# A change to a kernel

A Trainium2 kernel in Tile. Each change is traced through the code before it is run; then its result is given, and at the end why.

## The inputs

From the reference program:

~~~python
D_MODEL = 1024
BATCH = 1
SEQ = 128
DEPTH = 1
DEC_BATCH = 1
DEC_SEQ = 512
PAST_LEN = 128
GRID_W = 64
N_HEADS = 16
N_KV_HEADS = 4
HEAD_DIM = 64
ATT_WIDTH = N_HEADS * HEAD_DIM
KV_WIDTH = N_KV_HEADS * HEAD_DIM
CONV_WIDTH = D_MODEL
CONV_K = 3
D_FF = 2816
Q_BLOCK = 128
ROPE_THETA = 10000.0
AXIS_DIM = HEAD_DIM // 2
N_ADA = 6
EPS = 1e-6
IN_SPLITS = (ATT_WIDTH, KV_WIDTH, KV_WIDTH, CONV_WIDTH, CONV_WIDTH, CONV_WIDTH, D_MODEL, D_MODEL)
IN_WIDTH = 3 * CONV_WIDTH + ATT_WIDTH + 2 * KV_WIDTH + 2 * D_MODEL
kernel_name = "hybrid_diffusion_prefix_gqa_shortconv_step"
_drawn_inputs = setup_inputs
def setup_inputs(seed: int = 0) -> dict:
    key = jax.random.key(seed)
    ks = jax.random.split(key, 24)
    f32 = jnp.float32
    nrm = lambda k, shape, s: (jax.random.normal(k, shape, f32) * s)
    gain = lambda k, shape: 1.0 + 0.05 * jax.random.normal(k, shape, f32)
    return {
        "x_prompt": nrm(ks[0], (BATCH, SEQ, D_MODEL), 1.0),
        "x_sample": nrm(ks[1], (DEC_BATCH, DEC_SEQ, D_MODEL), 1.0),
        "cache_k": nrm(ks[2], (DEC_BATCH, DEPTH, PAST_LEN, N_KV_HEADS, HEAD_DIM), 1.0),
        "cache_v": nrm(ks[3], (DEC_BATCH, DEPTH, PAST_LEN, N_KV_HEADS, HEAD_DIM), 1.0),
        "c": nrm(ks[4], (DEC_BATCH, D_MODEL), 1.0),
        "c_ctx": nrm(ks[5], (D_MODEL,), 1.0),
        "w_ada": nrm(ks[6], (DEPTH, D_MODEL, N_ADA * D_MODEL), 0.5 * D_MODEL ** -0.5),
        "b_ada": nrm(ks[7], (DEPTH, N_ADA * D_MODEL), 0.01),
        "g_pre1": gain(ks[8], (DEPTH, D_MODEL)),
        "g_post1": gain(ks[9], (DEPTH, D_MODEL)),
        "g_pre2": gain(ks[10], (DEPTH, D_MODEL)),
        "g_post2": gain(ks[11], (DEPTH, D_MODEL)),
        "w_in": nrm(ks[12], (DEPTH, D_MODEL, IN_WIDTH), D_MODEL ** -0.5),
        "q_norm": gain(ks[13], (DEPTH, HEAD_DIM)),
        "k_norm": gain(ks[14], (DEPTH, HEAD_DIM)),
        "w_att_out": nrm(ks[15], (DEPTH, ATT_WIDTH, D_MODEL), ATT_WIDTH ** -0.5),
        "conv_w": nrm(ks[16], (DEPTH, CONV_K, CONV_WIDTH), CONV_K ** -0.5),
        "w_conv_out": nrm(ks[17], (DEPTH, CONV_WIDTH, D_MODEL), CONV_WIDTH ** -0.5),
        "w_o": nrm(ks[18], (DEPTH, D_MODEL, D_MODEL), D_MODEL ** -0.5),
        "w_up": nrm(ks[19], (DEPTH, D_MODEL, 2 * D_FF), D_MODEL ** -0.5),
        "conv_ffn": nrm(ks[20], (DEPTH, CONV_K, 2 * D_FF), CONV_K ** -0.5),
        "w_down": nrm(ks[21], (DEPTH, D_FF, D_MODEL), D_FF ** -0.5),
    }
def setup_inputs(seed=0):
    import zlib
    import numpy as np
    out = dict(_drawn_inputs(seed))
    spreads = {}
    factors = {'cache_k': 8.0,
     'cache_v': 8.0,
     'b_ada': 3.529,
     'g_post1': 3.463,
     'g_pre2': 2.903,
     'g_post2': 3.943,
     'q_norm': 8.0}
    for name, (base, spread) in spreads.items():
        noise = np.random.default_rng([zlib.crc32(name.encode()), seed]).standard_normal(out[name].shape)
        drawn = base * np.exp(spread * noise) if base else spread * noise
        out[name] = __import__('jax').numpy.asarray(drawn.astype(out[name].dtype))
    for name, factor in factors.items():
        out[name] = (out[name] * factor).astype(out[name].dtype)
    return out
~~~

## The kernel

This version passes the check below. Parts that the changes do not touch are left out, as marked.

~~~python
import math
from contextlib import ExitStack
import numpy as np
import concourse.bass as bass
import concourse.tile as tile
from concourse import mybir
from concourse.masks import make_identity
from concourse._compat import with_exitstack
F32 = mybir.dt.float32
F32R = mybir.dt.float32r
AF = mybir.ActivationFunctionType
ALU = mybir.AluOpType
AX = mybir.AxisListType
D = 1024
KT = 8
NCTX = 128
NTOK = 640
NT = 5
HD = 64
NH = 16
NKV = 4
DFF = 2816
NJ = DFF // 128
NCOL = 644
HALF = NCOL // 2
NACT = NCOL - 2
NRING = 4
FLAG = 3
DLAG = 4
EPS = 1e-6
# ... lines 31 to 38 stand in the diff
KADD = 1
F_LOAD = 5
F_TAB = 6
XB = 4
# ... lines 43 to 49 stand in the diff
    t = np.arange(n)
    row = (t // gw).astype(np.float32)
    col = (t % gw).astype(np.float32)
    inv = np.power(np.float32(10000.0), -np.arange(0, axis, 2, dtype=np.float32) / np.float32(axis)).astype(np.float32)
    out = np.zeros((n, 2, 2, 2, axis // 2), np.float32)
    for a, pos in enumerate((row, col)):
        ang = (pos[:, None] * inv[None, :]).astype(np.float32)
        c, s = np.cos(ang), np.sin(ang)
        out[:, 0, a, 0] = c
        out[:, 0, a, 1] = c
        out[:, 1, a, 0] = -s
        out[:, 1, a, 1] = s
    return np.ascontiguousarray(out.reshape(4, 128, 2, HD).transpose(1, 0, 2, 3))
@with_exitstack
def trunk_layer(ctx, tc, x_prompt, x_sample, cache_k, cache_v, c, c_ctx, w_ada, b_ada, g_pre1, g_post1, g_pre2,
# ... lines 65 to 67 left out
    V, S, G, PE = nc.vector, nc.scalar, nc.gpsimd, nc.tensor
# ... lines 69 to 77 left out
    const = ctx.enter_context(tc.tile_pool(name="const", bufs=1))
    wp = ctx.enter_context(tc.tile_pool(name="wp", bufs=3))
    ra = ctx.enter_context(tc.tile_pool(name="ra", bufs=1))
# ... lines 81 to 84 left out
    psa = single.enter_context(tc.tile_pool(name="psa", bufs=2, side="right", space=bass.MemoryType.PSUM))
    cnt = [0]
    def nm(s):
        cnt[0] += 1
        return f"{s}_{cnt[0]}"
    def region(pool, tag, shape, dtype, name):
        return pool.tile([128] + shape, dtype, tag=tag, name=name)
    def ps2():
        return ps.tile([128, 1024], F32, tag="s2", name=nm("s2"), bufs=3)
    def ps1():
        return psa.tile([128, 512], F32, tag="s1", name=nm("s1"), bufs=2)
    units = [(w_in, f, 1, O_K, 512) for f in range(KT)]
# ... lines 97 to 103 stand in the diff
        def __init__(self, parts, n):
            self.parts, self.n = parts, n
        def at(self, k, c0=0, cols=None):
            a = k * self.n + c0
            return tuple(x[:, a:a + (self.n if cols is None else cols)] for x in self.parts)
    def split(raw):
        n = raw.shape[1]
        hi = wp.tile([128, 1024], F32R, tag="whi", name=nm("whi"), bufs=3)
        lo = wp.tile([128, 1024], F32R, tag="wlo", name=nm("wlo"), bufs=3)
        S.activation(hi[:, :n], raw, AF.Copy)
# ... lines 114 to 127 stand in the diff
    def next_unit():
        i = state["next"]
        state["next"] += 1
        fetch(i + 3)
        cut_upto(i + 2)
        return state["cut"][i]
    def mm3(out, ah, al, bh, bl, start, stop):
        PE.matmul(out, ah, bh, start=start, stop=False)
        PE.matmul(out, ah, bl, start=False, stop=False)
        PE.matmul(out, al, bh, start=False, stop=stop)
    def gemm_block(out, unit, xh, xl, blk):
        b0, b1 = BLKS[blk]
        for k in range(KT):
            wh, wl = unit.at(k)
            mm3(out[:, OFF + b0:OFF + b1], wh, wl, xh[:, k, b0:b1], xl[:, k, b0:b1], k == 0, k == KT - 1)
    def gemm(xh, xl):
        unit, out = next_unit(), ps2()
        for blk in range(2):
            gemm_block(out, unit, xh, xl, blk)
        return out[:, OFF:OFF + NTOK]
    ident = const.tile([128, 128], F32, name="ident")
    make_identity(nc, ident)
    sel = const.tile([128, 32], F32, name="sel")
# ... lines 151 to 158 stand in the diff
    mod = const.tile([128, 4, 2, KT], F32, name="mod")
    bct = dp.tile([64, 128], F32, name="bct")
    hd = dp.tile([NT, 128, D], F32, name="hd")
    actd = dp.tile([NJ, 128, NACT], F32, name="actd")
    UH = region(ra, "r0", [KT, NTOK], F32R, "UH")
    UL = region(ra, "r1", [KT, NTOK], F32R, "UL")
    def rstd_of(ssq, n, inv, pool):
        var = pool.tile([128, n], F32, tag=f"var{n}", name=nm("var"), bufs=NT)
        r = pool.tile([128, n], F32, tag=f"rstd{n}", name=nm("rstd"), bufs=NT)
        G.tensor_scalar(out=var, in0=ssq, scalar1=inv, scalar2=EPS, op0=ALU.mult, op1=ALU.add)
        G.tensor_tensor(out=r, in0=var, in1=mhalf[:, :n], op=ALU.pow)
# ... lines 170 to 204 stand in the diff
        mrow = pool.tile([64, 128], F32, tag="mrow", name=nm("mrow"), bufs=1)
        V.tensor_copy(mrow[0:m, :], pt[0:m, 0:128])
        nc.sync.dma_start(bct[i0 * 2 * KT:i0 * 2 * KT + m, :], mrow[0:m, :])
    atts = ExitStack()
    kvp_ = atts.enter_context(tc.tile_pool(name="kv", bufs=1))
    with tc.tile_pool(name="pro", bufs=2) as pro:
        warm = pro.tile([128, 1], F32, name="warm", bufs=1)
        S.activation(warm, mhalf[:, 0:1], AF.Silu)
        wps = ps1()
        for _ in range(WARM):
            PE.transpose(wps[:, 0:128], ident, ident)
        def load_rows(srcs, eng):
# ... lines 217 to 223 left out
        rows1 = load_rows((c[0:1, :], c_ctx.unsqueeze(0), b_ada.unsqueeze(0), g_pre1), nc.scalar)
        araws = {}
        def ada_loads(f):
            araws[f] = []
            for o in (D, 0):
                raw = pro.tile([128, 1024], F32, tag="araw", name=nm("araw"), bufs=4)
                ada_load(raw, o + f * 128)
                araws[f].append(raw)
        XT = region(ra, "r3", [NT, D], F32, "XT")
        for t in range(NT):
            nc.sync.dma_start(XT[:, t, :], xrows(t))
        ada_loads(0)
# ... lines 236 to 243 stand in the diff
                                op0=ALU.add)
        xT = region(ra, "r2", [KT, NTOK], F32, "xT")
        xns = []
        for t in range(NT):
            xt = XT[:, t, :]
            xn = pro.tile([128, D], F32, tag="xn", name=nm("xn"), bufs=XB)
            junk = pro.tile([128, D], F32, tag="junk", name=nm("junk"), bufs=1)
            ssq = pro.tile([128, 1], F32, tag="ssq", name=nm("ssq"), bufs=NT)
            S.activation(junk, xt, AF.Square, accum_out=ssq)
            r = rstd_of(ssq, 1, 1.0 / D, pro)
            V.tensor_scalar(out=xn, in0=xt, scalar1=r, scalar2=None, op0=ALU.mult)
            p = ps2()
            for k in range(KT):
                PE.transpose(p[:, k * 128:(k + 1) * 128], xn[:, k * 128:(k + 1) * 128], ident)
            src = p.rearrange("p (k c) -> p k c", c=128)
            dst = xT[:, :, t * 128:(t + 1) * 128]
# ... lines 260 to 288 left out
        def kv_mm(f, ts, unit):
            for t in ts:
                sl = slice(t * 128, (t + 1) * 128)
# ... lines 292 to 294 left out
        KH = kvp_.tile([128, NKV, NTOK], F32R, name="KH")
        KL = kvp_.tile([128, NKV, NTOK], F32R, name="KL")
        KCH = kvp_.tile([128, NKV, 128], F32R, name="KCH")
        KCL = kvp_.tile([128, NKV, 128], F32R, name="KCL")
        VV = kvp_.tile([128, 6, 256], F32, name="VV")
        def turn(x, idn):
# ... lines 301 to 304 left out
        def k_turn(t, kd):
            p = turn(kd, ident)
            c0 = 0 if t in (0, 5) else t * 128
# ... lines 308 to 311 left out
        for f in range(KT):
# ... lines 313 to 321 left out
            if f == F_LOAD:
# ... lines 323 to 330 left out
                both = [kvp_.tile([128, 9, HD], F32, name=x) for x in ("tabq", "tabk")]
                gains = [x[:, 8:9, :] for x in both]
                tabs = [x[:, 0:8, :].rearrange("p (t s) d -> p t s d", s=2) for x in both]
                for gain, src in zip(gains, (q_norm, k_norm)):
                    nc.sync.dma_start(gain[:, 0, :], src.broadcast_to((128, HD)))
            if f == F_TAB:
                V.tensor_scalar(out=gains[0], in0=gains[0], scalar1=HD ** -0.5, scalar2=None, op0=ALU.mult)
                for i in range(2):
                    for a in range(2):
                        V.tensor_tensor(out=tabs[i][:, :, 0, a * 32:a * 32 + 32], in0=rt[:, :, 0, a * 32:a * 32 + 32],
                                        in1=gains[i][:, :, a * 32:a * 32 + 32].broadcast_to((128, 4, 32)), op=ALU.mult)
                        for hf in range(2):
                            d0, s0 = a * 32 + hf * 16, a * 32 + (1 - hf) * 16
                            V.tensor_tensor(out=tabs[i][:, :, 1, d0:d0 + 16], in0=rt[:, :, 1, d0:d0 + 16],
                                            in1=gains[i][:, :, s0:s0 + 16].broadcast_to((128, 4, 16)), op=ALU.mult)
            if f == F_TAB:
                k_turn(5, ck)
                ptr = ps1()
                PE.transpose(ptr[:, 0:48], rows2, ident[0:48, 0:48])
                V.tensor_copy(feat[:, 72:120], ptr[:, 0:48])
                V.tensor_scalar(out=feat[:, F_POST1:F_POST2 + KT], in0=feat[:, F_POST1:F_POST2 + KT], scalar1=D ** 0.5, scalar2=None,
                                op0=ALU.mult)
    AH = region(ra, "r2", [KT, NTOK], F32R, "AH")
    AL = region(ra, "r3", [KT, NTOK], F32R, "AL")
# ... lines 355 to 391 stand in the diff
                PE.transpose(p[:, i * 128:(i + 1) * 128], qfs[g, t][:, 2 * i:2 * i + 2].rearrange("p h d -> p (h d)"), ident)
# ... lines 393 to 408 stand in the diff
            if t < 3:
                room = at.tile([128, 5, 256], F32, tag="PT", name=nm("room"), bufs=3)
                kf, tm = (room[:, i, :].rearrange("p (h d) -> p h d", d=HD) for i in range(2))
                kd = room[:, 2:4, :].rearrange("p a (b s d) -> p (a b) s d", s=2, d=HD)
            else:
                room = wide([128, 2, NKV, HD], "room")
                kf, tm = room[:, 0], room[:, 1]
                kd = wide([128, NKV, 2, HD], "room")
            rk = at.tile([128, 4], F32, tag="rk", name=nm("rk"), bufs=NT)
            rotated(kvp[t][:, 0:256], t, 1, kf, tm, rk)
            for h in range(NKV):
                S.activation(kd[:, h], kf[:, h:h + 1, :].broadcast_to((128, 2, HD)), AF.Copy, scale=rk[:, h:h + 1])
            if t == 0:
                nc.scalar.dma_start(new_v.rearrange("t h d -> t (h d)"), VV[:, 5, :])
                nc.scalar.dma_start(new_k, kd[:, :, 0, :])
            kds[t] = kd
        for t in range(NT + K_AHEAD):
            if t < NT:
                k_post(t)
            i = t - K_AHEAD
            if i < 0:
# ... lines 430 to 578 stand in the diff
            pools.append(ctx.enter_context(tc.tile_pool(name="pb", bufs=1, space=bass.MemoryType.PSUM)))
        return pools[i >= 2].tile([128, 512], F32, tag=f"b{i}", name=nm(f"b{i}"))
    cut, raws, pair, TT = {}, {}, {}, {}
    def hi_of(key, raw, to=None):
        n = raw.shape[1]
        if to is None:
            to = tuple(wp.tile([128, 1024], F32R, tag=x, name=nm(x), bufs=3)[:, :n] for x in ("whi", "wlo"))
        cut[key] = (raw, *to)
        S.activation(to[0], raw, AF.Copy)
    def lo_of(key):
        raw, hi, lo = cut[key]
        V.tensor_tensor(out=lo, in0=raw, in1=hi.bitcast(F32), op=ALU.subtract)
    def block(out, key, half, right, start, stop):
        _, hi, lo = cut[key]
# ... lines 593 to 605 left out
        V.tensor_tensor(out=dst, in0=pair[j][b], in1=pair.pop((j, tag)), op=ALU.add)
    def minus(out, a, b):
        V.tensor_tensor(out=out, in0=a, in1=b, op=ALU.subtract)
    def minus_both(out, a, b):
        V.scalar_tensor_tensor(out=out, in0=a, scalar=-1.0, in1=b, op0=ALU.mult, op1=ALU.subtract)
# ... lines 611 to 615 left out
    MS = WB[:, 2 * NTOK:2 * NTOK + 2048]
    ROWS = [WA[:, i * NTOK:(i + 1) * NTOK] for i in range(4)] + [WB[:, i * NTOK:(i + 1) * NTOK] for i in range(4)]
# ... lines 618 to 626 left out
    def whole(out, name):
        hi, lo = TT["m" + name]
        V.tensor_tensor(out=out, in0=hi.bitcast(F32), in1=lo.bitcast(F32), op=ALU.add)
    def right_of(name, x):
        hi, lo = TT["m" + name]
        S.activation(hi, x, AF.Copy)
        V.tensor_tensor(out=lo, in0=x, in1=hi.bitcast(F32), op=ALU.subtract)
# ... lines 634 to 639 left out
        for h, (b0, b1) in enumerate(BLKS):
# ... lines 641 to 653 left out
    def col_load(key, w, c0):
        raw = raws[key] = raw_tile()
# ... lines 656 to 662 left out
    def msums(m):
        a1, a2 = raws["m", m, 0], raws["m", m, 1]
        s1, s2, s3, s4 = (MS[:, i * 512:(i + 1) * 512] for i in range(4))
        def add(out, a, b):
            V.tensor_tensor(out=out, in0=a, in1=b, op=ALU.add)
        def both():
# ... lines 669 to 671 left out
    def mhi(m, part):
        src = {0: raws["m", m, 0], 1: MS[:, 0:1024], 2: MS[:, 1024:2048], 3: raws["m", m, 1][:, 512:1024]}[part]
# ... lines 674 to 677 left out
    def mix(m, extra):
# ... lines 679 to 681 left out
        def step(x):
# ... lines 683 to 685 left out
        def more(i):
# ... lines 687 to 755 left out
        for out, (b0, b1) in zip(outs, BLKS):
# ... lines 757 to 772 left out
        S.activation(x, x, AF.Sigmoid, scale=sign)
# ... lines 774 to 777 left out
    for m, (x, i) in enumerate(PAIRS):
# ... lines 779 to 781 left out
        before = PAIRS[m - 1] if m else (None, None)
        e, o = 2 * before[1] if m else 0, 2 * before[1] + 1 if m else 0
        if before[0] in ("GA", "GC"):
# ... lines 785 to 790 left out
        elif before[0] == "X":
            c0, c1, y0, y1 = ROWS[:4]
# ... lines 793 to 799 left out
        elif before[0] == "B":
            c0, c1, y0, y1, b0, b1 = ROWS[:6]
# ... lines 802 to 815 left out
    for j in range(KT):
# ... lines 817 to 824 left out
        _, hi, lo = cut["v", j]
        outs = plain_gemm(j + 2, hi, lo, BH, BL)
        sg = ROWS[j]
        for out, (b0, b1) in zip(outs, BLKS):
            times(sg[:, b0:b1], out, sg[:, b0:b1])
        V.tensor_tensor(out=sg, in0=sg, in1=MA[:, j, :], op=ALU.add)
# ... lines 831 to 836 left out
    UFS = [x[:, 0:4 * NCOL].rearrange("p (k c) -> p k c", c=NCOL) for x in r7]
# ... lines 838 to 852 left out
    def right_hi(name, src, a=0, b=HALF):
        S.activation(TT[name][0][:, :, a:b], QUAD[src][:, :, a:b], AF.Copy)
    def right_lo(name, src, a=0, b=HALF):
        V.tensor_tensor(out=TT[name][1][:, :, a:b], in0=QUAD[src][:, :, a:b], in1=TT[name][0][:, :, a:b].bitcast(F32), op=ALU.subtract)
# ... lines 857 to 872 left out
        V.tensor_scalar(out=neg, in0=neg, scalar1=-1.0, scalar2=None, op0=ALU.mult)
# ... lines 874 to 877 left out
        G.tensor_scalar(out=ssq[t][:, 0:1], in0=ssq[t][:, 0:1], scalar1=D * EPS, scalar2=None, op0=ALU.add)
    def scaled(t, i):
        cs = slice(i * 512, (i + 1) * 512)
        V.tensor_tensor(out=TX[:, 2 + t % 2, cs], in0=(PA, PB)[i][t], in1=WR[:, 1 if t == 0 else 0, cs], op=ALU.mult)
# ... lines 882 to 887 left out
        G.tensor_tensor(out=r, in0=r, in1=mhalf[:, 0:1], op=ALU.pow)
# ... lines 889 to 893 left out
        V.scalar_tensor_tensor(out=h, in0=TX[:, 2 + t % 2, :], scalar=roots[t], in1=h, op0=ALU.mult, op1=ALU.add)
# ... lines 895 to 899 left out
        V.tensor_scalar(out=TX[:, t % 2, :], in0=WR[:, 2 + t % 3, :], scalar1=roots[t], scalar2=None, op0=ALU.mult)
        if t + 3 < NT:
            row_load(t + 3)
    turned = {}
# ... lines 904 to 907 left out
    def modulated(t, hf):
        row = 1 if t == 0 else 0
        c0 = 1 if t == 0 else 2 + t * 128
        for k in range(4):
            f = 4 * hf + k
            dst, src = UFS[hf][:, k, c0:c0 + 128], turned[t, hf][:, k * 128:(k + 1) * 128]
# ... lines 914 to 946 left out
        dst = crows(j)[i][:, tok * HALF:(tok + 1) * HALF]
        S.activation(dst, plain_out[j, tok, i], AF.Copy, scale=(1.0, -1.0)[i])
# ... lines 949 to 965 left out
        block(pair[j][b], (j, part), half, RIGHT[x], x in ("A11", "A12", "S1"), True)
# ... lines 967 to 985 left out
        V.tensor_tensor(out=ys[0], in0=ys[0], in1=ys[1], op=ALU.mult)
# ... lines 987 to 993 left out
        V.tensor_tensor(out=parts[1], in0=ys[0], in1=parts[0].bitcast(F32), op=ALU.subtract)
# ... lines 995 to 997 left out
            raw = dn["raw"][q] = raw_tile()
# ... lines 999 to 1005 left out
        hi, lo = (room["wd"][:, i, :] for i in range(2))
        V.tensor_tensor(out=lo, in0=dn["raw"][q], in1=hi.bitcast(F32), op=ALU.subtract)
    def wd_step(pm, t, act, w, start, stop):
        c0 = 0 if t == 0 else 1 + t * 128
# ... lines 1010 to 1020 left out
        pair[j] = tuple(bank(n)[:, 0:HALF] for n in BANKS[j])
# ... lines 1022 to 1092 left out
    for row in (1, 0):
# ... lines 1094 to 1096 left out
        raw = raws["o", q] = raw_tile()
# ... lines 1098 to 1135 left out
        sl = slice(t * 128, (t + 1) * 128)
# ... lines 1137 to 1277 left out
        row = 1 if t == 0 else 0
        cs = slice(n * 512, (n + 1) * 512)
        S.activation(JK[:, t % 2, :], pm, AF.Square, accum_out=ssqs[:, t, n:n + 1])
        V.tensor_tensor(out=EX[:, t, cs], in0=pm, in1=G2[:, row, cs], op=ALU.mult)
        first, second = ssqs[:, t, 0:1], ssqs[:, t, 1:2]
# ... lines 1283 to 1286 left out
        G.tensor_tensor(out=second, in0=second, in1=first, op=ALU.add)
        G.tensor_tensor(out=second, in0=second, in1=mhalf[:, 0:1], op=ALU.pow)
# ... lines 1289 to 1299 left out
    for row in range(2):
# ... lines 1301 to 1357 left out
def kernel(**inputs):
# ... lines 1359 to 1368 left out
    for name, a in arrays.items():
        args.append(nc.dram_tensor(name, a.shape, _mybir.dt.from_np(a.dtype), kind="ExternalInput").ap())
    for i, (shape, dtype) in enumerate(_OUTS):
        dt = _mybir.dt.from_np(_np.dtype(dtype))
        args.append(nc.dram_tensor(f"out_{i}_dram", shape, dt, kind="ExternalOutput").ap())
# ... lines 1374 to 1377 left out
~~~

## The check

Each version is built for the chip and then run in the instruction-level simulator with its race detector on. The run must end, and the outputs must be finite and agree with the reference within bounds. A version can fail by a data race, a semaphore race, a deadlock, NaN or inf, wrong values, a read of memory that it has not written, or a refusal by the build. The simulator fills memory that was never written with NaN and refuses most reads of bytes that still belong to an earlier tile. Tile gives a tile its slot at its first write; tiles of one tag take their slots in the order in which the code first writes them, while other ready work may be reordered; a deadlock over slots is found when the kernel is built.

## Change 1, to the kernel above

~~~diff
--- before.py
+++ after.py
@@ -31,8 +31,6 @@
 O_K, O_V, O_B, O_C, O_X, O_GA, O_GC = 1024, 1280, 1536, 2560, 3584, 4608, 5632
 OFF = 192
 BLKS = ((0, 320), (320, 640))
-LAG = 3
-NPOOL = (0, 1, 2, 3)
 ZB = 4
 Q2 = 2
 K_AHEAD = 2
@@ -43,7 +41,6 @@
 WARM = 20
 ROWS_AT = 2
 EARLY = (2, 4)
-N_LAST = 7 - len(EARLY)
 SEGS = ((0, NCTX), (NCTX, NTOK))
 def rope_tables():
     n, gw, axis = 512, 64, 32
@@ -97,7 +94,7 @@
     units += [(w_in, 4 * i, 4, g * 256, 256) for g in range(NKV) for i in range(2)]
     units += [(w_in, 0, KT, O_GA + j * 128, 128) for j in range(2)] + [(w_att_out, 0, KT, j * 128, 128) for j in range(KT)]
     rest = [(w_down, 2 * q, 2, 512, 512) for q in (NJ // 2 - 2, NJ // 2 - 1, *range(NJ // 2 - 2))]
-    state = {"next": 0, "raw": [], "cut": []}
+    state = {"next": 0, "raw": [], "cut": [], "limit": 10}
     def raw_tile():
         return wp.tile([128, 1024], F32, tag="raw", name=nm("raw"), bufs=3)
     class Unit:
@@ -114,14 +111,14 @@
         V.tensor_tensor(out=lo[:, :n], in0=raw, in1=hi[:, :n].bitcast(F32), op=ALU.subtract)
         return hi, lo
     def fetch(i):
-        while len(state["raw"]) < min(i, len(units)):
+        while len(state["raw"]) < min(i, len(units), state["limit"]):
             w, k0, nk, c0, n = units[len(state["raw"])]
             raw = raw_tile()
             nc.sync.dma_start(raw[:, :nk * n].rearrange("p (k c) -> p k c", c=n),
                               w[k0 * 128:(k0 + nk) * 128, c0:c0 + n].rearrange("(k p) c -> p k c", p=128))
             state["raw"].append(raw)
     def cut_upto(m):
-        while len(state["cut"]) < min(m, len(units)):
+        while len(state["cut"]) < min(m, len(units), state["limit"]):
             w, k0, nk, c0, n = units[len(state["cut"])]
             raw = state["raw"][len(state["cut"])]
             state["cut"].append(Unit(split(raw[:, :nk * n]), n))
@@ -151,8 +148,9 @@
     V.reduce_sum(sel, ident.rearrange("p (j c) -> p c j", c=32), axis=AX.X)
     mhalf = const.tile([128, 8], F32, name="mhalf")
     G.memset(mhalf, -0.5)
-    s32 = const.tile([128, KT, 32], F32, name="s32")
+    s32 = const.tile([128, 32 * KT + 30], F32, name="s32")
     G.memset(s32, 0.0)
+    svec = s32[:, 0:32 * KT].rearrange("p (k c) -> p k c", c=32)
     feat = const.tile([128, 120], F32, name="feat")
     F_B, F_PRE1, F_POST1, F_PRE2, F_POST2, F_CONV = 16, 64, 72, 80, 88, 96
     scsh = const.tile([128, KT, 4], F32, name="scsh")
@@ -170,35 +168,38 @@
         return r
     def ada_load(raw, c0):
         nc.sync.dma_start(raw.rearrange("p (k c) -> p k c", c=128), w_ada[:, c0:c0 + 128].rearrange("(k p) c -> p k c", p=128))
-    def ada_mm(out, raw):
+    def ada_mm(out, raw, row=0, start=True, stop=True):
         for k in range(KT):
             j = 32 * (k % 4)
-            PE.matmul(out[j:j + 32, :], s32[:, k, :], raw[:, k * 128:(k + 1) * 128], start=k < 4, stop=k >= 4, tile_position=(0, j))
-    ada_raw, ada_e = {}, {}
-    def ada2_load(i, make):
-        ada_raw[i] = make()
+            PE.matmul(out[j:j + 32, :], s32[:, 32 * k + 30 - row:32 * k + 62 - row], raw[:, k * 128:(k + 1) * 128], start=start and k < 4,
+                      stop=stop and k >= 4, tile_position=(0, j))
+    ada_raw = {}
+    def ada2_load(i):
+        ada_raw[i] = raw_tile()
         ada_load(ada_raw[i], (2, 4, 3, 5)[i // KT] * D + (i % KT) * 128)
-    def ada2_mm(i, pool):
+    def ada2_mm(i):
+        p = ps1()[:, 0:128]
+        for n in range(2):
+            ada_mm(p, ada_raw[2 * i + n], 2 * ((2 * i + n) % 16), n == 0, n == 1)
+        return p
+    def ada2_keep(i, p, acc):
+        a = acc[:, i // KT * 128:i // KT * 128 + 128]
+        if i % KT == 0:
+            V.tensor_copy(a, p)
+        else:
+            V.tensor_tensor(out=a, in0=a, in1=p, op=ALU.add)
+    def ada2_fold(acc):
         p = ps1()
-        for n in range(2):
-            ada_mm(p[:, n * 128:(n + 1) * 128], ada_raw[2 * i + n])
-        ada_e[i] = pool.tile([128, 256], F32, tag="z", name=nm("e"), bufs=ZB)
-        S.activation(ada_e[i], p[:, 0:256], AF.Copy)
-    def ada2_fold(i):
-        p = ps1()
-        for n in range(2):
-            PE.matmul(p[:, 2 * n:2 * n + 2], ada_e[i][:, n * 128:(n + 1) * 128], sel[:, 0:2], start=True, stop=True)
-        ada2_mod(i, p)
-    def ada2_mod(i, p):
-        for n in range(2):
-            which, f = (2 * i + n) // KT, (2 * i + n) % KT
-            b = F_B + (2, 4, 3, 5)[which] * KT + f
-            if which == 2:
-                V.tensor_scalar(out=mod[:, which, :, f], in0=p[:, 2 * n:2 * n + 2], scalar1=feat[:, b:b + 1], scalar2=None, op0=ALU.add)
-            else:
-                gn = (F_POST1, F_PRE2, None, F_POST2)[which] + f
-                V.tensor_scalar(out=mod[:, which, :, f], in0=p[:, 2 * n:2 * n + 2], scalar1=feat[:, b:b + 1],
-                                scalar2=feat[:, gn:gn + 1], op0=ALU.add, op1=ALU.mult)
+        for i in range(2):
+            PE.matmul(p[:, 32 * i:32 * i + 32], acc[:, i * 128:(i + 1) * 128], sel, start=True, stop=True)
+        for which in range(4):
+            src = p[:, 16 * which:16 * which + 16].rearrange("p (f r) -> p r f", r=2)
+            b = F_B + (2, 4, 3, 5)[which] * KT
+            V.tensor_tensor(out=mod[:, which], in0=src, in1=feat[:, b:b + KT].unsqueeze(1).broadcast_to((128, 2, KT)), op=ALU.add)
+            if which != 2:
+                gn = (F_POST1, F_PRE2, None, F_POST2)[which]
+                V.tensor_tensor(out=mod[:, which], in0=mod[:, which], in1=feat[:, gn:gn + KT].unsqueeze(1).broadcast_to((128, 2, KT)),
+                                op=ALU.mult)
     def mod_rows(i0, n, pool, pt):
         m = n * 2 * KT
         PE.transpose(pt[0:m, 0:128], mod[:, i0:i0 + n].rearrange("p i r f -> p (i r f)"), ident)
@@ -236,8 +237,8 @@
         def features():
             ptr = ps1()
             PE.transpose(ptr[:, 0:72], rows1, ident[0:72, 0:72])
-            S.activation(s32[:, :, 0], ptr[:, 0:8], AF.Silu)
-            S.activation(s32[:, :, 1], ptr[:, 8:16], AF.Silu)
+            S.activation(svec[:, :, 30], ptr[:, 0:8], AF.Silu)
+            S.activation(svec[:, :, 31], ptr[:, 8:16], AF.Silu)
             V.tensor_copy(feat[:, 0:72], ptr[:, 0:72])
             for o in (8, 32):
                 V.tensor_scalar(out=feat[:, F_B + o:F_B + o + 8], in0=feat[:, F_B + o:F_B + o + 8], scalar1=1.0, scalar2=None,
@@ -355,37 +356,47 @@
     with tc.tile_pool(name="att", bufs=2) as at:
         def wide(shape, s="pr"):
             return at.tile(shape, F32, tag="pr", name=nm(s), bufs=4)
-        def rotated(pz, t, i, out, tm, rstd):
+        def rotate(pz, t, i, out, tm):
             z = pz.rearrange("p (h d) -> p h d", d=HD)
             if t == 0:
                 V.tensor_tensor(out=out, in0=z, in1=gains[i].broadcast_to((128, 4, HD)), op=ALU.mult)
-            else:
-                z5, t5 = z.rearrange("p h (a s e) -> p h a s e", a=2, s=2), tm.rearrange("p h (a s e) -> p h a s e", a=2, s=2)
-                sn = tabs[i][:, t - 1, 1, :].rearrange("p (a s e) -> p a s e", a=2, s=2)
-                for hf in range(2):
-                    V.tensor_tensor(out=t5[:, :, :, hf, :], in0=z5[:, :, :, 1 - hf, :],
-                                    in1=sn[:, :, hf, :].unsqueeze(1).broadcast_to((128, 4, 2, 16)), op=ALU.mult)
-                V.tensor_tensor(out=out, in0=z, in1=tabs[i][:, t - 1:t, 0, :].broadcast_to((128, 4, HD)), op=ALU.mult)
-                (V if i == 1 and KADD else G).tensor_tensor(out=out, in0=out, in1=tm, op=ALU.add)
+                return
+            z5, t5 = z.rearrange("p h (a s e) -> p h a s e", a=2, s=2), tm.rearrange("p h (a s e) -> p h a s e", a=2, s=2)
+            sn = tabs[i][:, t - 1, 1, :].rearrange("p (a s e) -> p a s e", a=2, s=2)
+            for hf in range(2):
+                V.tensor_tensor(out=t5[:, :, :, hf, :], in0=z5[:, :, :, 1 - hf, :],
+                                in1=sn[:, :, hf, :].unsqueeze(1).broadcast_to((128, 4, 2, 16)), op=ALU.mult)
+            V.tensor_tensor(out=out, in0=z, in1=tabs[i][:, t - 1:t, 0, :].broadcast_to((128, 4, HD)), op=ALU.mult)
+            (V if i == 1 and KADD else G).tensor_tensor(out=out, in0=out, in1=tm, op=ALU.add)
+        def squares(pz):
             sq = at.tile([128, 4, HD], F32, tag="z", name=nm("sq"), bufs=ZB)
-            S.activation(sq, z, AF.Square)
+            S.activation(sq, pz.rearrange("p (h d) -> p h d", d=HD), AF.Square)
+            return sq
+        def factors(sq, rstd):
             ssq = at.tile([128, 4], F32, tag="ssq", name=nm("ssq"), bufs=NT)
             V.reduce_sum(ssq, sq, axis=AX.X)
             G.tensor_scalar(out=ssq, in0=ssq, scalar1=1.0 / HD, scalar2=EPS, op0=ALU.mult, op1=ALU.add)
             G.tensor_tensor(out=rstd, in0=ssq, in1=mhalf[:, :4], op=ALU.pow)
-        QH, QL, wq, rq, qfs = {}, {}, {}, {}, {}
+        def rotated(pz, t, i, out, tm, rstd):
+            rotate(pz, t, i, out, tm)
+            factors(squares(pz), rstd)
+        QH, QL, rq, qfs = {}, {}, {}, {}
         def q_begin(g):
             rq[g] = at.tile([128, NT, 4], F32, tag="rq", name=nm("rq"), bufs=2)
             QH[g], QL[g] = (at.tile([128, 2, NTOK], F32R, tag=x, name=nm(x), bufs=2) for x in ("QH", "QL"))
-            wq[g] = [next_unit(), next_unit()]
-        def q_mm(g, t):
+        def q_part(pz, g, t, ks):
             sl = slice(t * 128, (t + 1) * 128)
-            pz = (ps2() if g == 0 and t >= Q2 else ps1())[:, 0:256]
-            for k in range(KT):
-                mm3(pz, UH[:, k, sl], UL[:, k, sl], *wq[g][k // 4].at(k % 4), k == 0, k == KT - 1)
+            for k in ks:
+                mm3(pz, UH[:, k, sl], UL[:, k, sl], *state["cut"][KT + 2 * g + k // 4].at(k % 4), k == 0, k == KT - 1)
+        def q_rotate(pz, g, t):
             tm = at.tile([128, 4, HD], F32, tag="z", name=nm("zt"), bufs=ZB)
             qf = qfs[g, t] = at.tile([128, 4, HD], F32, tag="qf", name=nm("qf"), bufs=2)
-            rotated(pz, t, 0, qf, tm, rq[g][:, t, :])
+            rotate(pz, t, 0, qf, tm)
+        def q_mm(g, t):
+            pz = (ps2() if t >= Q2 else ps1())[:, 0:256]
+            q_part(pz, g, t, range(KT))
+            q_rotate(pz, g, t)
+            factors(squares(pz), rq[g][:, t, :])
         def q_turn(g, t):
             p = ps1()
             for i in range(2):
@@ -393,16 +404,42 @@
             src = p[:, 0:256].rearrange("p (i c) -> p i c", i=2)
             qh, ql = (x[g][:, :, t * 128:(t + 1) * 128] for x in (QH, QL))
             S.activation(qh, src, AF.Copy)
-            V.tensor_tensor(out=ql, in0=src, in1=qh.bitcast(F32), op=ALU.subtract)
+            def low():
+                V.tensor_tensor(out=ql, in0=src, in1=qh.bitcast(F32), op=ALU.subtract)
+            return low
         def scores(outs, g, pi, qs, kh, kl, ks):
             for n, (kk, q) in enumerate(((kh, QH[g]), (kl, QH[g]), (kh, QL[g]))):
                 for h in range(2):
                     rows = slice(64 * h, 64 * h + 64)
                     PE.matmul(outs[h], q[rows, pi, qs], kk[rows, g, ks], start=n == 0, stop=n == 2, tile_position=(64 * h, 0))
         q_begin(0)
-        n_ada = 0
-        for i in range(2):
-            ada2_load(i, raw_tile)
+        next_unit()
+        next_unit()
+        acc = at.tile([128, 256], F32, name="acc", bufs=1)
+        ring = [("a", i) for i in range(6)] + [("u", 10), ("u", 11)] + [("a", i) for i in range(6, 14)] + [("u", 12)]
+        ring += [("a", i) for i in (14, 15)] + [("u", 13)] + [("a", i) for i in range(16, 20)] + [("u", 14)]
+        ring += [("a", i) for i in (20, 21)] + [("u", 15)] + [("a", i) for i in range(22, 26)]
+        ring += [("a", i) for i in (26, 27)] + [("u", 16), ("g", 0)] + [("a", i) for i in range(28, 32)] + [("u", 17)]
+        at_ring, held = [0, 0], {}
+        def ring_load(upto):
+            while at_ring[0] < min(upto, len(ring)):
+                kind, i = ring[at_ring[0]]
+                if kind == "a":
+                    ada2_load(i)
+                elif kind == "g":
+                    held[0] = raw_tile()
+                else:
+                    state["limit"] = i + 1
+                    fetch(i + 1)
+                at_ring[0] += 1
+        def ring_used(n):
+            at_ring[1] += n
+            ring_load(at_ring[1] + 3)
+        def ada_use(i):
+            p = ada2_mm(i)
+            ring_used(2)
+            return lambda: ada2_keep(i, p, acc)
+        ring_load(2)
         kds = {}
         def k_post(t):
             S.activation(VV[:, 5 if t == 0 else t, :], kvp[t][:, 256:512], AF.Copy)
@@ -430,149 +467,225 @@
                 continue
             q_mm(0, i)
             if i in EARLY:
-                ada2_mm(n_ada, at)
-                for j in range(2 * n_ada + 2, 2 * n_ada + 4):
-                    ada2_load(j, raw_tile)
+                ada_use(EARLY.index(i))()
             k_turn(i, kds[i])
             if i > 0:
-                q_turn(0, i - 1)
-            if i in EARLY:
-                ada2_fold(n_ada)
-                n_ada += 1
-        q_turn(0, NT - 1)
-        PT, prob, both_sc = {}, {}, []
-        def scores_ctx(g):
-            pc = ps2().rearrange("p (h i c) -> p h i c", h=2, c=128)
-            for i in range(2):
-                scores([pc[:, h, i, :] for h in range(2)], g, i, slice(0, 128), KCH, KCL, slice(0, 128))
-            pc4 = pc[:, :, 0:2, :].rearrange("p h i c -> p i h c")
-            mx = at.tile([128, 4], F32, tag="mxc", name=nm("mx"), bufs=1)
-            V.tensor_reduce(out=mx.rearrange("p (i h) -> p i h", h=2), in_=pc4, axis=AX.X, op=ALU.max, negate=True)
-            V.tensor_tensor(out=mx, in0=mx, in1=rq[g][:, 0, :], op=ALU.mult)
-            pr = wide([128, 4, 128])
-            sm = at.tile([128, 4], F32, tag="smc", name=nm("sm"), bufs=1)
-            for h in range(4):
-                S.activation(pr[:, h, :], pc4[:, h // 2, h % 2, :], AF.Exp, bias=mx[:, h:h + 1], scale=rq[g][:, 0, h:h + 1],
-                             accum_out=sm[:, h:h + 1])
-            V.reciprocal(sm, sm)
-            G.tensor_tensor(out=pr, in0=pr, in1=sm.unsqueeze(2).broadcast_to((128, 4, 128)), op=ALU.mult)
-            return pr
-        def scores_lat(g, qh, pi, qi, h):
-            q0 = NCTX + qh * 256 + qi * 128
-            if h == 0:
-                both_sc[:] = [ps2(), ps2()]
-                for b0, b1 in BLKS:
-                    scores([x[:, OFF + b0:OFF + b1] for x in both_sc], g, pi, slice(q0, q0 + 128), KH, KL, slice(b0, b1))
-            sv = both_sc[h][:, OFF:OFF + NTOK]
-            mx = at.tile([128, 1], F32, tag="mx", name=nm("mx"), bufs=4)
-            V.tensor_reduce(out=mx, in_=sv, axis=AX.X, op=ALU.max, negate=True)
-            rs = rq[g][:, 1 + 2 * qh + qi, 2 * pi + h:2 * pi + h + 1]
-            V.tensor_tensor(out=mx, in0=mx, in1=rs, op=ALU.mult)
-            pr = wide([128, NTOK])
-            sm = at.tile([128, 1], F32, tag="sm", name=nm("sm"), bufs=4)
-            S.activation(pr, sv, AF.Exp, bias=mx, scale=rs, accum_out=sm)
-            V.reciprocal(sm, sm)
-            if (2 * pi + h) in NPOOL:
+                q_turn(0, i - 1)()
+        q_turn(0, NT - 1)()
+        fixed = ctx.enter_context(ExitStack())
+        fixed.enter_context(tc.manual_schedule(engines={mybir.EngineType.PE, mybir.EngineType.Activation, mybir.EngineType.DVE}))
+        PT = {}
+        def small(tag, n=1, bufs=4):
+            return at.tile([128, n], F32, tag=tag, name=nm(tag), bufs=bufs)
+        def cut_hi(i):
+            raw = state["raw"][i]
+            hi, lo = (wp.tile([128, 1024], F32R, tag=x, name=nm(x), bufs=3) for x in ("whi", "wlo"))
+            S.activation(hi, raw, AF.Copy)
+            def low():
+                V.tensor_tensor(out=lo, in0=raw, in1=hi.bitcast(F32), op=ALU.subtract)
+                ring_used(1)
+            state["cut"].append(Unit((hi, lo), units[i][4]))
+            return low
+        class Step:
+            def __init__(self, g, place=None):
+                self.g, self.place = g, place
+                self.ctx = place is None
+                self.pr = {}
+                if self.ctx:
+                    p = ps2().rearrange("p (h i c) -> p h i c", h=2, c=128)
+                    for i in range(2):
+                        scores([p[:, h, i, :] for h in range(2)], g, i, slice(0, 128), KCH, KCL, slice(0, 128))
+                    self.sc = p[:, :, 0:2, :].rearrange("p h i c -> p i h c")
+                else:
+                    qh, pi, qi = place
+                    q0 = NCTX + qh * 256 + qi * 128
+                    both = [ps2(), ps2()]
+                    for b0, b1 in BLKS:
+                        scores([x[:, OFF + b0:OFF + b1] for x in both], g, pi, slice(q0, q0 + 128), KH, KL, slice(b0, b1))
+                    self.sc = [x[:, OFF:OFF + NTOK] for x in both]
+            def most(self, h):
+                if self.ctx:
+                    self.mx = small("mxc", 4, 1)
+                    V.tensor_reduce(out=self.mx.rearrange("p (i h) -> p i h", h=2), in_=self.sc, axis=AX.X, op=ALU.max, negate=True)
+                    V.tensor_tensor(out=self.mx, in0=self.mx, in1=rq[self.g][:, 0, :], op=ALU.mult)
+                    return
+                qh, pi, qi = self.place
+                mx = small("mx")
+                V.tensor_reduce(out=mx, in_=self.sc[h], axis=AX.X, op=ALU.max, negate=True)
+                rs = rq[self.g][:, 1 + 2 * qh + qi, 2 * pi + h:2 * pi + h + 1]
+                V.tensor_tensor(out=mx, in0=mx, in1=rs, op=ALU.mult)
+                self.pr[h] = (mx, rs)
+            def exps(self, h):
+                if self.ctx:
+                    pr, self.sm = at.tile([128, 4, 128], F32, tag="pr", name=nm("pr"), bufs=4), small("smc", 4, 1)
+                    for i in range(4):
+                        S.activation(pr[:, i, :], self.sc[:, i // 2, i % 2, :], AF.Exp, bias=self.mx[:, i:i + 1],
+                                     scale=rq[self.g][:, 0, i:i + 1], accum_out=self.sm[:, i:i + 1])
+                    self.pr = pr
+                    return
+                mx, rs = self.pr[h]
+                pr, sm = wide([128, NTOK]), small("sm")
+                S.activation(pr, self.sc[h], AF.Exp, bias=mx, scale=rs, accum_out=sm)
+                self.pr[h] = (pr, sm)
+            def shares(self, h):
+                if self.ctx:
+                    V.reciprocal(self.sm, self.sm)
+                    G.tensor_tensor(out=self.pr, in0=self.pr, in1=self.sm.unsqueeze(2).broadcast_to((128, 4, 128)), op=ALU.mult)
+                    return
+                pr, sm = self.pr[h]
+                V.reciprocal(sm, sm)
                 G.tensor_tensor(out=pr, in0=pr, in1=sm.broadcast_to((128, NTOK)), op=ALU.mult)
-            else:
-                V.tensor_scalar(out=pr, in0=pr, scalar1=sm, scalar2=None, op0=ALU.mult)
-            return pr
-        def stage_a(it):
-            prob[it] = scores_ctx(it[0]) if len(it) == 1 else scores_lat(*it)
-        def stage_b(it):
-            pr = prob.pop(it)
-            p = ps2()
-            if len(it) == 1:
-                for h in range(4):
-                    PE.transpose(p[:, h * 128:(h + 1) * 128], pr[:, h, :], ident)
-                PT[it] = at.tile([128, 4, 128], F32, tag="PT", name=nm("PT"), bufs=3)
-                S.activation(PT[it], p[:, 0:512].rearrange("p (h c) -> p h c", c=128), AF.Copy)
-                return
-            g, qh, pi, qi, h = it
-            for k in range(5):
-                PE.transpose(p[:, k * 128:(k + 1) * 128], pr[:, k * 128:(k + 1) * 128], ident)
-            if qi == 0:
-                PT[g, qh, pi, h] = at.tile([128, 5, 256], F32, tag="PT", name=nm("PT"), bufs=3)
-            src = p[:, 0:640].rearrange("p (k c) -> p k c", c=128)
-            dst = PT[g, qh, pi, h][:, :, qi * 128:(qi + 1) * 128]
-            if h == 0 or qi == 0:
-                S.activation(dst, src, AF.Copy)
-            else:
-                V.tensor_copy(dst, src)
-        def stage_c(it):
-            g = it[0]
+                self.pr[h] = pr
+            def turned(self, h):
+                p = ps2()
+                if self.ctx:
+                    for i in range(4):
+                        PE.transpose(p[:, i * 128:(i + 1) * 128], self.pr[:, i, :], ident)
+                    dst = PT[self.g, "c"] = at.tile([128, 4, 128], F32, tag="PT", name=nm("PT"), bufs=3)
+                    return lambda: S.activation(dst, p[:, 0:512].rearrange("p (h c) -> p h c", c=128), AF.Copy)
+                qh, pi, qi = self.place
+                for k in range(5):
+                    PE.transpose(p[:, k * 128:(k + 1) * 128], self.pr[h][:, k * 128:(k + 1) * 128], ident)
+                if qi == 0:
+                    PT[self.g, qh, pi, h] = at.tile([128, 5, 256], F32, tag="PT", name=nm("PT"), bufs=3)
+                dst = PT[self.g, qh, pi, h][:, :, qi * 128:(qi + 1) * 128]
+                src = p[:, 0:640].rearrange("p (k c) -> p k c", c=128)
+                return lambda v=False: V.tensor_copy(dst, src) if v else S.activation(dst, src, AF.Copy)
+        def values(g, pair=None):
             vcol = slice(g * HD, (g + 1) * HD)
-            if len(it) == 5 and it[3:] != (1, 1):
-                return
             pv = ps1()
-            if len(it) == 1:
+            if pair is None:
+                pt = PT.pop((g, "c"))
                 for h in range(4):
                     o = 64 * (h % 2)
-                    PE.matmul(pv[o:o + 64, (h // 2) * 128:(h // 2) * 128 + 128], VV[:, 5, vcol], PT[it][:, h, :], start=True, stop=True,
+                    PE.matmul(pv[o:o + 64, (h // 2) * 128:(h // 2) * 128 + 128], VV[:, 5, vcol], pt[:, h, :], start=True, stop=True,
                               tile_position=(0, o))
                 dst, lo = AH[:, 2 * g:2 * g + 2, 0:128], AL[:, 2 * g:2 * g + 2, 0:128]
                 src = pv[:, 0:256].rearrange("p (h c) -> p h c", c=128)
             else:
-                g, qh, pi, qi, h = it
+                qh, pi = divmod(pair, 2)
+                pts = [PT.pop((g, qh, pi, h)) for h in range(2)]
                 for k in range(5):
                     for h in (0, 1):
-                        PE.matmul(pv[64 * h:64 * h + 64, 0:256], VV[:, k, vcol], PT[g, qh, pi, h][:, k, :], start=k == 0, stop=k == 4,
+                        PE.matmul(pv[64 * h:64 * h + 64, 0:256], VV[:, k, vcol], pts[h][:, k, :], start=k == 0, stop=k == 4,
                                   tile_position=(0, 64 * h))
                 q0 = NCTX + qh * 256
                 dst, lo = AH[:, 2 * g + pi, q0:q0 + 256], AL[:, 2 * g + pi, q0:q0 + 256]
                 src = pv[:, 0:256]
-            S.activation(dst, src, AF.Copy)
-            V.tensor_tensor(out=lo, in0=src, in1=dst.bitcast(F32), op=ALU.subtract)
-        items = []
+            return (lambda: S.activation(dst, src, AF.Copy),
+                    lambda: V.tensor_tensor(out=lo, in0=src, in1=dst.bitcast(F32), op=ALU.subtract))
+        def gate_part(p, c0, c1, ks):
+            for k in ks:
+                mm3(p, *state["cut"][16].at(k), UH[:, k, c0:c1], UL[:, k, c0:c1], k == 0, k == KT - 1)
+        n_ada, last, after1, after2 = len(EARLY), None, [], []
         for g in range(NKV):
-            items += [(g,)] + [(g, qh, pi, qi, h) for qh in range(2) for pi in range(2) for qi in range(2) for h in range(2)]
-        def ada_at(g, m):
-            step, count = (6, 3) if g + 1 < NKV else (3 if N_LAST < 6 else 2, N_LAST)
-            return {0: 1, 1: 2}.get((m - 1) % step, 0) if 0 < m <= step * count else 0
-        for n, it in enumerate(items):
-            g, m = it[0], n % 17
-            more = g + 1 < NKV
-            if more and m == 0:
+            if g + 1 < NKV:
                 q_begin(g + 1)
-            stage_a(it)
-            if more and m % 3 == 0 and m < 15:
-                q_mm(g + 1, m // 3)
-            if ada_at(g, m) == 1:
-                ada2_mm(n_ada, at)
-                for i in range(2 * n_ada + 2, min(2 * n_ada + 4, 4 * KT)):
-                    ada2_load(i, raw_tile)
-            if n >= LAG:
-                stage_b(items[n - LAG])
-            if n > LAG:
-                stage_c(items[n - LAG - 1])
-            if more and m >= 4 and m % 3 == 1:
-                q_turn(g + 1, (m - 4) // 3)
-            if ada_at(g, m) == 2:
-                ada2_fold(n_ada)
-                n_ada += 1
-        assert 2 * n_ada == 4 * KT
-        first = []
-        for n in range(2):
-            first.append((next_unit(), ps2()))
-        gemm_block(first[0][1], first[0][0], UH, UL, 0)
-        for n in range(LAG):
-            stage_b(items[n - LAG])
-            stage_c(items[n - LAG - 1])
-            if n == 0:
-                gemm_block(first[0][1], first[0][0], UH, UL, 1)
-        gemm_block(first[1][1], first[1][0], UH, UL, 0)
-        stage_c(items[-1])
-        gemm_block(first[1][1], first[1][0], UH, UL, 1)
+            for i in range(9):
+                low1, low2, late_hi = [], [], []
+                st = Step(g) if i == 0 else Step(g, ((i - 1) // 4, (i - 1) // 2 % 2, (i - 1) % 2))
+                turn = {0: (g, 2) if g else None, 2: (g, 3) if g else None, 4: (g, 4) if g else None}.get(i)
+                if g + 1 < NKV and i in (5, 7):
+                    turn = (g + 1, (i - 5) // 2)
+                if turn and i != 2:
+                    low1.append(q_turn(*turn))
+                if i == 2:
+                    hi, lo = values(g)
+                    hi()
+                    low1.append(lo)
+                for h in range(1 if st.ctx else 2):
+                    st.most(h)
+                    st.exps(h)
+                for f in low1:
+                    f()
+                qt = None
+                if g + 1 < NKV and i in (3, 5, 7):
+                    qt = (g + 1, (i - 3) // 2)
+                elif g and i in (0, 2):
+                    qt = (g, 3 + i // 2)
+                blk = (i - 3) // 2 if g + 1 == NKV and i in (3, 5, 7) else None
+                if i in (4, 6, 8) or (i == 1 and g):
+                    hi, lo = values(*((g - 1, 3) if i == 1 else (g, (i - 4) // 2)))
+                    late_hi.append(hi)
+                    low2.append(lo)
+                if qt:
+                    pz = ps1()[:, 0:256]
+                    q_part(pz, *qt, range(4))
+                if blk is not None:
+                    c0, c1 = 256 * blk, min(256 * blk + 256, NTOK)
+                    pz = ps1()[:, 0:c1 - c0]
+                    gate_part(pz, c0, c1, range(4))
+                st.shares(0)
+                for f in after1:
+                    f()
+                if last:
+                    copy = last.turned(0)
+                    if last.ctx:
+                        copy()
+                    else:
+                        copy(qt is None and blk is None)
+                for f in late_hi:
+                    f()
+                if qt:
+                    q_part(pz, *qt, range(4, KT))
+                if blk is not None:
+                    gate_part(pz, c0, c1, range(4, KT))
+                if i in ((0, 2, 4, 6, 8) if g == 0 else (1, 4, 6)):
+                    low2.append(ada_use(n_ada))
+                    n_ada += 1
+                if turn and i == 2:
+                    low2.append(q_turn(*turn))
+                if not st.ctx:
+                    st.shares(1)
+                u = {1: 10 + 2 * g, 2: 11 + 2 * g}.get(i) if g + 1 < NKV else {2: 16, 8: 17}.get(i)
+                if u:
+                    low2.append(cut_hi(u))
+                for f in low2:
+                    f()
+                for f in after2:
+                    f()
+                if last and not last.ctx:
+                    last.turned(1)()
+                after1, after2 = [], []
+                if qt:
+                    def rotation(pz=pz, qt=qt):
+                        q_rotate(pz, *qt)
+                        sq = squares(pz)
+                        after2.append(lambda: factors(sq, rq[qt[0]][:, qt[1], :]))
+                    if i == 2:
+                        after1.append(rotation)
+                    else:
+                        rotation()
+                if blk is not None:
+                    S.activation(held[0][:, c0:c1], pz, AF.Copy)
+                last = st
+        assert 2 * n_ada == 4 * KT and at_ring[0] == len(ring)
+        state["limit"], state["next"] = 1 << 20, 18
+        gate1 = ps2()
+        def gate1_part(blk, ks):
+            b0, b1 = BLKS[blk]
+            for k in ks:
+                mm3(gate1[:, OFF + b0:OFF + b1], *state["cut"][17].at(k), UH[:, k, b0:b1], UL[:, k, b0:b1], k == 0, k == KT - 1)
+        fetch(20)
+        gate1_part(0, range(4))
+        ada2_fold(acc)
+        last.turned(0)(True)
+        gate1_part(0, range(4, KT))
+        last.turned(1)()
+        gate1_part(1, range(4))
+        hi, lo = values(NKV - 1, 3)
+        hi()
+        lo()
+        cut_upto(19)
+        gate1_part(1, range(4, KT))
     atts.close()
     rb = ctx.enter_context(tc.tile_pool(name="rb", bufs=1))
     sm_ = ctx.enter_context(tc.tile_pool(name="sm", bufs=2))
     MA = region(rb, "r4", [KT, NTOK], F32, "MA")
-    for i, (_, out) in enumerate(first):
-        S.activation(MA[:, KT - 2 + i, :], out[:, OFF:OFF + NTOK], AF.Sigmoid)
+    S.activation(MA[:, KT - 2, :], held[0][:, 0:NTOK], AF.Sigmoid)
+    S.activation(MA[:, KT - 1, :], gate1[:, OFF:OFF + NTOK], AF.Sigmoid)
     single.close()
     pools = [ctx.enter_context(tc.tile_pool(name="pa", bufs=1, side="right", space=bass.MemoryType.PSUM))]
-    fixed = ctx.enter_context(ExitStack())
-    fixed.enter_context(tc.manual_schedule(engines={mybir.EngineType.PE, mybir.EngineType.Activation, mybir.EngineType.DVE}))
     def bank(i):
         if i >= 2 and len(pools) == 1:
             early.close()
~~~

### Trace

**Step 1. The diff in order.**
- Constants: `LAG`, `NPOOL` and `N_LAST` go.
- `state["limit"]` = 10 bounds `fetch` and `cut_upto` (tags raw, whi, wlo; 3 slots each).
- `s32` becomes [128, 286] with view `svec`. `ada_mm` takes a shifted 32-column window, `row`, `start` and `stop`.
- `ada2_*`: PSUM s1 tiles added into `acc` [128,256], with one fold into `mod`.
- `features` writes columns 30 and 31 of `svec`.
- `rotated` is split into `rotate`, `squares` and `factors`. `q_mm` is split, and `q_turn` returns its low half.
- A ring orders raw loads. `held[0]` is a raw tile for gate 0.
- Attention is rewritten as `Step` under `manual_schedule`, which now begins earlier (tags s1 ×2, s2 ×3, pr ×4, PT ×3, z ×4).
- The tail: `gate1` in s2, gate 0 from `held[0]`.

**Step 2. Shifted weights.** Does another block's value enter the window? The window is `32 * k + 30 - row : 32 * k + 62 - row`. At row 0, k=0 it covers 30..61: columns 0 and 1 hold the values, while 32..61 are zeros and 62 is excluded. At row 30 it covers 0..31, with values at columns 30 and 31. At k=7, row 0, it ends at 286, the tile's width. `G.memset(s32, 0.0)` covers the whole tile, so no NaN enters. The first caller uses row 0, and its output rows 0 and 1 are as before.

**Step 3. Accumulation bits.** In `ada2_mm`, n=0 starts at k<4, one start per quadrant j=0,32,64,96. k=4..7 and all of n=1 accumulate. The Trainium skill's PSUM page says that a first matmul clears the bank only in the quadrants it writes, so the four groups stay independent. M is 32 each, so all 128 rows are written.

**Step 4. Fold indices.** Unit u=2i+n lands in row 2(u%16)+r of `acc` half u//16. `sel` sums the four quadrants, giving column 32(u//16)+2(u%16)+r = 2u+r. The reader takes 16·which+2f+r with u=8·which+f: equal. `ada2_keep` copies at i=0 and i=8 and adds otherwise, so `acc` is written before it is read. The formula (p+b)·g, without g for which=2, is unchanged. Each VectorE operation has at most one PSUM input.

**Step 5. Ring counts.** Can an item be used before its load, or a fourth slot be wanted? After the early uses of a0..a3, used=4 and loaded=7.
- g=0: i=0 uses a4,a5 → 6/9. i=1 u10 → 7/10. i=2 a6,a7 (places 8,9) → 9/12, then u11 → 10/13. i=4 → 12/15, i=6 → 14/17, i=8 → 16/19.
- g=1: i=1 a14,a15 (17,18) → 18/21, u12 → 19/22. i=2 u13 → 20/23. i=4 → 22/25, i=6 → 24/27.
- g=2: i=1 → 26/29, u14 → 27/30. u15 → 28/31, then 30/33 and 32/35.
- g=3: i=1 a26,a27 → 34/37. i=2 u16 → 35/38. i=4 → 37/40, i=6 → 39/41. i=8 u17 → 40.

Every used place is below the loaded count, and at most three items are outstanding. `n_ada` = 2+5+3+3+3 = 16 and the ring length is 41, so the assert holds.

**Step 6. `held[0]`.** Its place is counted at 35, yet it is first written by `S.activation(held[0][:, c0:c1], ...)` at g=3, i=3. Does that order jam? a28 and a29 are first written before it, at i=1 and i=2. u16 was freed by its low half at i=2, leaving one slot. a30 and a31 then await a28 and a29, read at i=4. At the end `fetch(20)` needs two slots: u17, a30 and a31 are done. Blocks 0–256, 256–512 and 512–640 fill all 640 columns read by the sigmoid.

**Step 7. whi/wlo.** Slots rotate by three. u13 replaces u10, last read by `q_part(…,1,4,range(4))` at g=1, i=2, before `cut_hi(13)` in the same step. u16 replaces u13, done at g=2, i=2. u17 replaces u14, done at g=3, i=2. u18 replaces u15. The indices `KT + 2 * g + k // 4`, 16 and 17 match the append order.

**Step 8. s1 under fixed order.** Two slots; does TensorE ever wait on a reader that waits on TensorE?
- i=0: `q_turn(g,2)` is freed in low1; `pz` is freed by the rotation.
- i=1: values and ada, both freed in low2.
- i=2: values(g) is freed in low1. `pz` of t=4 stays live. `q_turn(g,3)`, coded after low1, takes the freed slot.
- i=3: the old `pz` and the new one, two live; the old is freed in `after1`.
- i=4: `q_turn` is freed in low1, then values and ada.
- i=5 and i=7: turn, then `pz`. i=6 and i=8: values plus at most ada.

Never three live, and each freeing read precedes the next claim in code.

**Step 9. s2, pr, PT.**
- s2: two scores tiles plus `turned(0)`. `turned(1)` takes a scores slot freed by `exps`. The next scores take the two others.
- pr: two current plus two of `last`; the older pair is transposed before the new scores.
- PT: pair 3 of g-1 is read at i=1 before ctx PT is written, and ctx is read at i=2 before pair 0. Pairs 0, 1 and 2 are read at i=4, 6 and 8 before the next pair's first copy.

No cycle appears.

**Step 10. Data readiness.** Step i=5 reads t=3, turned at i=2 from the rotation of i=0. i=6 reads t=4, turned at i=4 from the rotation in `after1` of i=3. `factors` for t=3 run at i=1 and for t=4 at i=3. `after2` is looked up late: the postponed rotation appends to the list drained later in i=3. Its `sq` and `qt` are local. qf has two slots: at i=3, (g,4) and (g+1,0); (g,4) is freed by `q_turn` at i=4 before (g+1,1) at i=5.

**Step 11. Tail.** `gate1` keeps one s2 slot and the two `turned` tiles take the others. Its blocks are 192..512 and 512..832, each in its own bank, so a start in one does not disturb the other. `cut_upto(19)` and `next` = 18 match the old hand-over (old i=17: fetch 20, cut 19). The sigmoids precede `single.close()`.

**Step 12. Space.** Visible SBUF bytes per partition: ra 81920, wp 36864, kv 35328, const 2688, att 10240+4096+160+2048+192+20480+15360+160+128+128+64+1024 = 54080. The sum is 210880 against about 208 KiB. Growth is 1152. Left-out lines may hold more in these pools, so the margin stays open.

**Step 13. Forecast.** No ordering, slot or index fault shows. The riskiest access is `held[0]`, written late in a three-slot ring; it is closed by the count `ring_load(at_ring[1] + 3)`, which reserves its place. What remains open is space in unseen pools. The forecast is that the version passes.

Verdict before the run: it passes the check (chance of passing: 82 in 100).

### Result

The version passed the check. It also gave the right result on a Trainium2 chip.

## Why change 1 passed

A near version deadlocked:

~~~text
DeadlockException: Deadlock detected!
Tile raw_669_3575 (needed by I-3576, InstActivation from kernel.py::661) is waiting for a slot of tag 'raw' of pool 'wp' (bufs=3); all of that tag's slots are held by raw_633_3393, raw_634_3395, raw_651_3484.
Tile s1_679_3608 (needed by I-3609, InstMatmult from kernel.py::568) is waiting for a slot of tag 's1' of pool 'psa' (bufs=2); all of that tag's slots are held by s1_662_3520, s1_672_3591.
If the tiles on a line above must be live at the same time, raise bufs= for their tag or give some of them another tag.
  line 1488, in kernel: with _tile.TileContext(nc, schedule_with_timeline_sim=True) as tc:
~~~

From that version to this one:

~~~diff
--- before.py
+++ after.py
@@ -420,6 +420,6 @@
         ring += [("a", i) for i in (14, 15)] + [("u", 13)] + [("a", i) for i in range(16, 20)] + [("u", 14)]
         ring += [("a", i) for i in (20, 21)] + [("u", 15)] + [("a", i) for i in range(22, 26)]
-        ring += [("a", i) for i in (26, 27)] + [("u", 16)] + [("a", i) for i in range(28, 32)] + [("u", 17)]
-        at_ring = [0, 0]
+        ring += [("a", i) for i in (26, 27)] + [("u", 16), ("g", 0)] + [("a", i) for i in range(28, 32)] + [("u", 17)]
+        at_ring, held = [0, 0], {}
         def ring_load(upto):
             while at_ring[0] < min(upto, len(ring)):
@@ -427,4 +427,6 @@
                 if kind == "a":
                     ada2_load(i)
+                elif kind == "g":
+                    held[0] = raw_tile()
                 else:
                     state["limit"] = i + 1
@@ -576,5 +578,4 @@
             for k in ks:
                 mm3(p, *state["cut"][16].at(k), UH[:, k, c0:c1], UL[:, k, c0:c1], k == 0, k == KT - 1)
-        gate0 = None
         n_ada, last, after1, after2 = len(EARLY), None, [], []
         for g in range(NKV):
@@ -657,7 +658,5 @@
                         rotation()
                 if blk is not None:
-                    if blk == 0:
-                        gate0 = raw_tile()
-                    S.activation(gate0[:, c0:c1], pz, AF.Copy)
+                    S.activation(held[0][:, c0:c1], pz, AF.Copy)
                 last = st
         assert 2 * n_ada == 4 * KT and at_ring[0] == len(ring)
@@ -684,5 +683,5 @@
     sm_ = ctx.enter_context(tc.tile_pool(name="sm", bufs=2))
     MA = region(rb, "r4", [KT, NTOK], F32, "MA")
-    S.activation(MA[:, KT - 2, :], gate0[:, 0:NTOK], AF.Sigmoid)
+    S.activation(MA[:, KT - 2, :], held[0][:, 0:NTOK], AF.Sigmoid)
     S.activation(MA[:, KT - 1, :], gate1[:, OFF:OFF + NTOK], AF.Sigmoid)
     single.close()
~~~

The tightest place is the raw ring (`bufs=3`) at g=3. Gate 0's result is also a raw tile, first written at i=3 by `S.activation(held[0][:, c0:c1], pz, AF.Copy)`. `("g", 0)` in `ring` counts it, so `ring_load(at_ring[1] + 3)` has loaded only a28 and a29 by then. With u16 freed by its low half at i=2, one slot remains.

The near version lacked that entry. After u16 it stood at 35 used and 38 loaded: a28, a29 and a30. Counting `nm` calls in code order from the two loads at i=1, which are raw_633 and raw_634 (a28 and a29), a30 at i=2 is raw_651 and `gate0` at i=3 is raw_669.

I-3576 is then the gate copy, waiting for a slot that only the i=4 `ada_use` frees. Under `manual_schedule` that use stands on TensorE behind the `values` matmul I-3609. I-3609 waits for s1_679 while s1_662, the gate's `pz`, and s1_672, the `q_turn` tile, are held. The `q_turn` copy stands on ScalarE behind I-3576, which closes the cycle.

The deciding rule, slots taken at first write with engines in code order, comes from the statement of the check, the code's `manual_schedule` and the message.

The trace in hindsight. Step 6 decided it: a28 and a29 written first, u16 freed, one slot left for `held[0]`. Step 5 supplies the counts, which recount correctly: 34/37 after i=1, 35/38 after u16, 41 entries. Step 8 covers the other half, two s1 slots never exceeded. Step 12's visible sum of 210880 recounts, but left-out lines kept the margin open; the passing build settles that the space suffices.

To carry over. When a long-lived tile shares a tag with a prefetch ring under a fixed engine order, count it in the ring's look-ahead and check that at its first write fewer than `bufs` other tiles are unread.
